# A change to a kernel

A Trainium2 kernel in raw Bass. Each change is traced through the code before it is run; then its result is given, and at the end why.

## The inputs

From the reference program:

~~~python
D_MODEL = 1024
BATCH = 1
SEQ = 1024
DEPTH = 1
N_HEADS = 8
HEAD_DIM = 64
ATT_WIDTH = N_HEADS * HEAD_DIM
PATTERNS = ((128, 1), (512, 4), (2048, 16))
SSM_GROUPS = 16
SSM_GROUP_CH = 16
SSM_WIDTH = SSM_GROUPS * SSM_GROUP_CH
SSM_STATE = 64
D_FF = 2048
CONV_W = 3
IN_WIDTH = 3 * ATT_WIDTH + SSM_WIDTH + 2 * D_MODEL
EPS = 1e-6
NEG_INF = -1e30
CHUNK = 128
A_GROUPS = 8
A_WIDTH = 512
A_HEAD = A_WIDTH // A_GROUPS
B_WIDTH = 512
CONV_WIDTH = 3
C_WIDTH = 512
POOL_WINDOWS = (2, 4, 8, 16)
C_GROUP = C_WIDTH // len(POOL_WINDOWS)
IN_TOTAL = 3 * A_WIDTH + 4 * B_WIDTH + 2 * C_WIDTH + 3 * D_MODEL
RMS_EPS = 1e-6
LN_EPS = 1e-5
_first_inputs = second_inputs
_narrow_inputs = second_inputs
_drawn_inputs = setup_inputs
def setup_inputs(seed=0):
    out = dict(first_inputs(seed))
    for name, value in second_inputs(seed + 1).items():
        if name != "x":
            out[name + "_2"] = value
    return out
def setup_inputs(seed=0):
    import zlib
    import numpy as np
    out = dict(_drawn_inputs(seed))
    spreads = {}
    factors = {'g_mix': 8.0,
     'b_gate': 8.0,
     'a_re': 64.0,
     'a_im': 46.8,
     'log_dt': 55.544,
     'b_re': 64.0,
     'b_im': 57.88,
     'c_re': 64.0,
     'c_im': 58.752,
     'b_glu': 8.0,
     'g_ffn': 5.034,
     'b_conv': 7.328}
    for name, (base, spread) in spreads.items():
        noise = np.random.default_rng([zlib.crc32(name.encode()), seed]).standard_normal(out[name].shape)
        drawn = base * np.exp(spread * noise) if base else spread * noise
        out[name] = __import__('jax').numpy.asarray(drawn.astype(out[name].dtype))
    for name, factor in factors.items():
        out[name] = (out[name] * factor).astype(out[name].dtype)
    return out
~~~

## The kernel

This version passes the check below. Parts that the changes do not touch are left out, as marked.

~~~python
from contextlib import ExitStack, contextmanager
import numpy as np
import concourse.bass as bass
from concourse import mybir
ACT = mybir.ActivationFunctionType
ALU = mybir.AluOpType
F32 = mybir.dt.float32
F32R = mybir.dt.float32r
P = 128
T = 1024
D = 1024
KD = D // P
HALF = 512
NB = 256
HEADS, HD = 8, 64
ATT = HEADS * HD
KA = ATT // P
# ... lines 18 to 28 left out
QB = T // P
# ... lines 30 to 34 left out
N_US, N_QKV, N_GATE, N_PROJ, N_OUT, N_FFN = 0, 1, 7, 15, 19, 23
# ... lines 36 to 55 left out
ADA_PARTS = ((0, 0, 4), (0, 4, 8), (1, 0, 8), (2, 0, 8), (3, 0, 8))
# ... lines 57 to 65 left out
def units_before(n):
    n -= blocks_before(n)
    return 2 * n if n <= N_PROJ else 30 + 4 * (n - N_PROJ) if n <= N_OUT else 2 * n + 8
def splits_before(n):
    return n - blocks_before(n)
# ... lines 71 to 74 left out
ROWS_A = dict(b_ada=48, g_mix=8, b_gate=16, g_ffn=8, b_conv=16, c=8, a_re=8, a_im=8, d_skip=2, b_glu=2,
# ... lines 76 to 78 left out
    at, out = 0, {}
# ... lines 80 to 83 left out
AHEAD = 3
# ... lines 85 to 90 left out
RAISED = """gate_read qkv_read o_ready proj_read out_read down_read y_ready pv f_ready pt0 sm_ready""".split()
# ... lines 92 to 121 left out
def build(nc, a, out):
    ctx = ExitStack()
    with ctx:
        base = -(-nc.sbuf_base // 512) * 512
        kib = 1024
        def at(name, shape, offset, dt=F32):
            return nc.alloc_sbuf_tensor_at(name, shape, dt, offset=base + offset)
# ... lines 129 to 135 left out
        raw = at("raw", [P, 2, KD, NB], 128 * kib)
# ... lines 137 to 147 left out
        mod = keep("mod", [P, 48])
# ... lines 149 to 216 left out
        v_st = at("v_st", [P, 2, QB, P], 120 * kib)
        bias = at("bias", [P, 2, T], 146 * kib + 512)
        ada_lo = at("ada_lo", [P, KD // 2, NB], 154 * kib + 512)
# ... lines 220 to 226 stand in the diff
        neg_max = at("neg_max", [P, 4], 207 * kib)
        den = at("den", [P, 2, QB], 207 * kib + 32)
        rden = at("rden", [P, 2, QB // 2], 207 * kib + 96)
# ... lines 230 to 232 left out
        o_h = at("o_h", [P, KA, T], 112 * kib, F32R)
        o_l = at("o_l", [P, KA, T], 160 * kib, F32R)
# ... lines 235 to 259 left out
        tiles = [(h, qb) for h in range(HEADS) for qb in range(QB - 1, -1, -1)]
        NT = len(tiles)
        NH = QB
        STAGED = 5
# ... lines 264 to 270 stand in the diff
            return sum(is_long(i) for i in range(t + 1))
        def shorts(t):
            return t + 1 - longs(t)
        def head_rows(h):
            return slice(HD * (h % 2), HD * (h % 2) + HD)
        def token_half(i):
            return slice(0, HALF) if i % 2 else slice(HALF, T)
        ps = ctx.enter_context(nc.psum_tensor("ps", [P, 4, T], F32))
# ... lines 279 to 286 left out
        qk_d = nc.dram_tensor("qk_scratch", [2 * KA, P, T], F32).ap()
# ... lines 288 to 294 left out
        names = """vec_in const_in late_in g_row_in dve act colt colt_read c_ready consts_ready tr
            h_ready h_out ada_done mod_ready mod_read sq_ready sq_used std_ready rstd_ready t_ready hi_ready
            u_ready w_high w_half w_split gemm us_ready gate_read s5_pe s5_dve s5_act s5_store u_in s5_load qkv_read staged s_ready sm_ready
            p_ready pt0 pt1 ptc0 ptc1 pv o_ready oh_ready ot_ready proj_read mix_ready mh_ready
            merged_ready out_read acc_ready silu_ready a_read v_read fh_ready f_ready down_read
            sums_ready ada_summed ada_half first_half gate_sig y_spill y_in head0 ptshort diag_ready wst_done wst_ready wst_masked v2_read vn_ready sg_done sg_read
            pooled pool_done cp_ready mc_ready m2_high m2_ready s5_in mod2_ready passed
# ... lines 302 to 305 left out
        def pair(name, n=2):
            return [ctx.enter_context(nc.semaphore(f"{name}{i}")) for i in range(n)]
        ada_in, w_in_, ws_in = pair("ada_in"), pair("w_in"), pair("ws_in")
        gate_out, gate_back = pair("gate_out"), pair("gate_back")
        qkv_out, head_in, bias_in, v_in = pair("qkv_out"), pair("head_in"), pair("bias_in"), pair("v_in")
        h_back, x2_back, row_out = pair("h_back"), pair("x2_back"), pair("row_out")
        x_in, dt_in = pair("x_in", QB // 2), ctx.enter_context(nc.semaphore("dt_in"))
        ada0_in, x2_out = pair("ada0_in", len(ADA_PARTS)), pair("x2_out")
# ... lines 314 to 332 left out
        def col_a(name, j=0, n=1):
            return cols_a[:, at_a[name] + j:at_a[name] + j + n]
        def col_b(name, j=0, n=1):
            return cols_b[:, at_b[name] + j:at_b[name] + j + n]
# ... lines 337 to 342 stand in the diff
            return slot(m)[:, HALF * (t % 2):HALF * (t % 2) + NB]
        def bank_of(n, name):
            i = 4 * (n % 2) + "abed".index(name)
# ... lines 346 to 394 left out
        def _(sp):
# ... lines 396 to 398 left out
            def ada_part_in(i):
                q, lo, hi = ADA_PARTS[i]
                for m, w in enumerate((ada_shift, ada_scale)):
                    col = slice(m * D + q * NB, m * D + q * NB + NB)
                    sp.dma_start(w[q][:, lo:hi, :], weights("w_ada", col, row=lo * P, k=hi - lo)).then_inc(ada0_in[i], 16)
            def first(k, col):
                sp.dma_start(raw[:, k, :, :], weights("w_in", bass.ds(col, NB))).then_inc(w_in_[k], 16)
            def first_chunks(lo, hi, done):
                sp.dma_start(raw[:, 0, lo:hi, :],
                             weights("w_in", bass.ds(3 * ATT, NB), row=lo * P, k=hi - lo)).then_inc(done, 16)
# ... lines 409 to 416 left out
            first(1, 0)
            for m, name in enumerate(("b_re", "b_im")):
                sp.dma_start(b_in[:, m], a[name][0].rearrange("(t g) n c -> (g n) t c", g=2)).then_inc(s["s5_in"], 16)
            for m, name in enumerate(("c_re", "c_im")):
# ... lines 421 to 424 left out
            sp.dma_start(h_d[0:KD - 2].rearrange("c p t -> p c t"), h_t[:, 0:KD - 2, :]).then_inc(s["h_out"], 16)
            for sem in [s[n] for n in RAISED] + gate_out:
                sp.sem_inc(sem, AHEAD)
# ... lines 428 to 437 stand in the diff
            def load_gate(m):
                load(N_GATE + m, (N_GATE + m) % 2, "w_in", 3 * ATT + SSM + m * NB)
# ... lines 440 to 480 left out
            def head(h):
                e, row = h % 2, slice(HD * (h % 2), HD * (h % 2) + HD)
                for half in range(2):
                    dst = slice(HD * half, HD * half + HD)
                    sp.dma_start(q2[dst, e, :].bitcast(F32), qk_d[h // 2, row, :]).then_inc(head_in[e], 16)
                    sp.dma_start(k_ll[dst, e, :].bitcast(F32), qk_d[KA + h // 2, row, :]).then_inc(head_in[e], 16)
            def head_bias(h):
                sp.dma_start(bias[:, h % 2, :], a["k_bias"][h]).then_inc(bias_in[h % 2], 16)
            def values_of(pair):
                sp.dma_start(v_st[:, pair % 2], v_d[:, :, P * pair:P * pair + P].rearrange("t p n -> p t n"))\
                  .then_inc(v_in[pair % 2], 16)
            def ada(b, half):
                sp.dma_start((ada_hi if half else ada_lo)[:],
                             weights("w_ada", bass.ds((N_ADA_EARLY + b) * NB, NB), row=half * D // 2, k=KD // 2))\
# ... lines 495 to 505 stand in the diff
            sp.wait_ge(s["s5_pe"], S5_PE["y_done"] + 1)
            sp.wait_ge(qkv_out[0], 16 * (KA // 2 + 1))
# ... lines 508 to 513 left out
            for half in range(2):
                ada(0, half)
# ... lines 516 to 521 left out
            load_gate(0)
            for k in range(2):
                sp.wait_ge(qkv_out[k], 16 * (KA + 1))
# ... lines 525 to 531 stand in the diff
                    sp.wait_ge(s["ada_half"], k)
                    ada(k, 0)
                if t % 4 == 2 and k < N_ADA - N_ADA_EARLY:
                    sp.wait_ge(s["ada_summed"], SUMMED + k)
# ... lines 536 to 547 stand in the diff
                        proj(m - KD)
                if t % 4 == 2:
                    sp.wait_ge(*beyond(rden_ready, t // 4 + 1))
                    sp.dma_start(rden_d[t // 4], rden[:, t // 4 % 2, :]).then_inc(rden_out[0], 16)
                if t % 4 == 3:
# ... lines 553 to 556 left out
                    sp.dma_start(over_den[head_rows(i // 2), :], rden_d[i].rearrange("p b -> (p b)").partition_broadcast(HD)).then_inc(rden_in[0], 16)
                if t == NT - 3:
                    sp.wait_ge(s["s_ready"], NT)
# ... lines 560 to 563 left out
                h = t // NH + 2
                if t % NH == 5 and h < HEADS:
                    sp.wait_ge(s["s_ready"], NH * (h - 1))
                    sp.wait_ge(s["sm_ready"], AHEAD + NH * (h - 1))
                    head(h)
                    head_bias(h)
            def gates(j):
                for th in range(2):
                    sp.wait_ge(gate_out[th], AHEAD + 16 * (KD + 2 * j + 2))
                for cg in range(2):
                    if j:
# ... lines 575 to 580 stand in the diff
            proj(3)
            for j in range(1, 4):
                gates(j)
# ... lines 584 to 597 left out
            def load_down(j):
                n, q = N_D + j, j // 4
                load(n, n % 2, "w_down", j % 4 * NB, row=q * W2, kc=K2)
            def f_store(p):
                for hl, done in enumerate((s["fh_ready"], s["f_ready"])):
# ... lines 603 to 610 left out
            for n in range(NF):
# ... lines 612 to 622 left out
                elif KIND[n] == "fa":
# ... lines 624 to 665 left out
            def load_unit(i):
# ... lines 667 to 671 left out
                else:
                    n = N_P + i - NS
                    load(n, n % 2, ("w_pa_2", "w_pb_2", "w_pc_2")[(i - NS) // 4], (i - NS) % 4 * NB, kc=K2)
# ... lines 675 to 684 left out
            def operand_out(x, c, n, rows, done, high, low):
                for hl, count in enumerate((high, low)):
# ... lines 687 to 736 left out
            def h_again(c):
                if c == 3:
                    sp.wait_ge(s["hs_sq"], 1)
                elif c > 3:
# ... lines 741 to 747 left out
            for m in range(2, 12):
                for c in {2: (0, 1, 2), 4: (3,), 5: (4, 5), 6: (6, 7)}.get(m, ()):
                    h_again(c)
                if m == 6:
                    sp.wait_ge(out_c, again(128))
                    sp.wait_ge(s["gemm"], base_p + 8)
                    for hl, x in enumerate((in2_h, in2_l)):
# ... lines 755 to 771 left out
            for i, (lo, hi) in enumerate(LAST_ROWS):
                sp.wait_ge(s["orow"], 2 * t + 1 + i)
                sp.dma_start(out[0, t * P:(t + 1) * P, lo:hi], o_row[:, t % 2, lo:hi]).then_inc(row_out[t % 2], 16)
# ... lines 775 to 777 left out
        def _(pool):
# ... lines 779 to 781 left out
            nc.gpsimd.memset(c_one[:], 0.0).then_inc(s["consts_ready"], 1)
            nc.gpsimd.memset(row_sum[:], 0.0).then_inc(s["consts_ready"], 1)
            pool.wait_ge(s["consts_ready"], 5)
# ... lines 785 to 791 stand in the diff
                if before is not None:
                    pool.wait_ge(s["gemm"], before)
                pool.sem_inc(s["passed"], 1)
                for half, done in enumerate((s["w_half"], s["w_split"])):
                    c = slice(half * kc // 2, (half + 1) * kc // 2)
                    nc.gpsimd.tensor_scalar(w_h[:, k, c, :], src[:, c, :], 1.0, None, ALU.mult).then_inc(s["w_high"], 1)
                    pool.wait_ge(s["w_high"], 2 * splits_before(n) + half + 1)
                    nc.gpsimd.tensor_tensor(w_l[:, k, c, :], src[:, c, :],
                                            w_h[:, k, c, :].bitcast(F32), ALU.subtract).then_inc(done, 1)
            def split_first():
                c = slice(0, 2)
                nc.gpsimd.tensor_scalar(w_h[:, 0, c, :], raw[:, 0, c, :], 1.0, None, ALU.mult).then_inc(w_first[0], 1)
                pool.wait_ge(*beyond(w_first, 1))
                nc.gpsimd.tensor_tensor(w_l[:, 0, c, :], raw[:, 0, c, :],
                                        w_h[:, 0, c, :].bitcast(F32), ALU.subtract).then_inc(w_first[0], 1)
            def split_half(n, half, high, done, lo=0):
                k, c = n % 2, slice(half * KD // 2 + lo, (half + 1) * KD // 2)
                nc.gpsimd.tensor_scalar(w_h[:, k, c, :], raw[:, k, c, :], 1.0, None, ALU.mult).then_inc(s["w_high"], 1)
                pool.wait_ge(s["w_high"], high)
                nc.gpsimd.tensor_tensor(w_l[:, k, c, :], raw[:, k, c, :],
                                        w_h[:, k, c, :].bitcast(F32), ALU.subtract).then_inc(done, 1)
            def late_half_first(n):
                pool.wait_ge(w_in_[n % 2], 16 * (n // 2 + 1))
                split_half(n, 1, 2 * splits_before(n) + 1, s["w_half"])
                pool.wait_ge(s["gemm"], units_before(n - 1))
                split_half(n, 0, 2 * splits_before(n) + 2, s["w_split"])
            def single(n, kc=KD, landed_ssm=None):
                split(n, n % 2, 16 * (n // 2 + 1), units_before(n - 1) if n >= 2 else None, kc, landed_ssm)
            stage_step = Steps(pool, s["staged"])
            def stage(h):
                e = h % 2
                own, other = slice(0, HD), slice(HD, P)
# ... lines 824 to 835 left out
            split_half(0, 0, 1, s["w_half"], lo=2)
            split_half(0, 1, 2, s["w_split"])
            pool.sem_inc(s["passed"], 1)
            pool.wait_ge(s["mod_read"], 4)
            for n in range(1, N_GATE - 1):
                single(n)
            stage(0)
            single(N_GATE - 1)
            stage(1)
            single(N_GATE)
            single(N_GATE + 1)
            for h in range(2, HEADS):
                stage(h)
                single(N_GATE + h)
            for j in range(4):
                single(N_PROJ + j, KA + 2, 16 * (j // 2 + 1))
# ... lines 852 to 855 left out
            def unit_weights(i):
                n = unit_of(i)
                w = raw[:, n % 2]
# ... lines 859 to 871 left out
                for o, x in enumerate((sum2[:], w11, sum1[:], w22, w21, w12, w12)):
# ... lines 873 to 879 left out
            def single_behind(n, m, i, kc):
                pool.wait_ge(s["prod_done"], NPRE * (i - 1) + (5 if m else 2))
                split(n, n % 2, 16 * (n // 2 + 1), None, kc)
# ... lines 883 to 916 left out
        def _(pe):
            def product_half(dst, k, cg, kc, high, low, th, kw=0, rest=None, each=None, base=0, after={}):
                tok = slice(HALF * th, HALF * th + HALF)
                for c in range(kc):
                    if rest is not None and c == kc // 2:
# ... lines 922 to 924 left out
                    for p, (w, x) in enumerate(((w_h, high), (w_h, low), (w_l, high))):
                        last = nc.tensor.matmul(dst[:, tok], w[:, k, kw + c, P * cg:P * cg + P], x[:, c, tok],
                                                start=(c == 0 and p == 0), stop=(c == kc - 1 and p == 2))
# ... lines 928 to 930 left out
            def product(dst, k, cg, kc, high, low, kw=0, rest=None, each=None):
                for th in range(2):
                    last = product_half(dst, k, cg, kc, high, low, th, kw, None if th else rest, None if th else each)
                return last
            def product_pair(slots, k, kc, high, low, ready, base=0, split=None, head=None, within={}):
                for c in range(kc):
# ... lines 937 to 942 left out
                    if split is not None and c == kc // 2:
# ... lines 944 to 949 left out
                    for i in range(4):
# ... lines 951 to 956 left out
                        for p, (w, x) in enumerate(((w_h, high), (w_h, low), (w_l, high))):
                            last = nc.tensor.matmul(slot(slots[cg])[:, tok], w[:, k, c, P * cg:P * cg + P], x[:, c, tok],
                                                    start=(c == 0 and p == 0), stop=(c == kc - 1 and p == 2),
# ... lines 960 to 974 left out
            def split_done(n):
                pe.wait_ge(s["w_split"], splits_before(n) + 1)
# ... lines 977 to 1081 left out
            def ada(dst, part):
                for cg in range(2):
                    last = nc.tensor.matmul(dst[:, cg:cg + 1], part[:, P * cg:P * cg + P], ones[:, 0:1], start=True, stop=True)
                return last
            def ada_rows(i):
                q, lo, hi = ADA_PARTS[i]
                pe.wait_ge(ada0_in[i], 32)
                for c in range(lo, hi):
                    for m, w in enumerate((ada_shift, ada_scale)):
# ... lines 1091 to 1094 left out
            def ada_columns(q):
# ... lines 1096 to 1102 left out
                last.then_inc(s["ada_done"], 1)
# ... lines 1104 to 1138 left out
            for j in range(3 * KA):
# ... lines 1140 to 1142 left out
            pe.wait_ge(s["qkv_read"], AHEAD + 6 * KA)
            def scores(t):
                h, qb = tiles[t]
                e = h % 2
                if t % NH == 0:
# ... lines 1148 to 1150 left out
                n = (qb + 1) * P
                for c0 in range(0, n, HALF):
                    w = min(HALF, max(2 * P, n - c0))
                    for k in (k_hh, k_ll):
                        last = nc.tensor.matmul(slot(t % 2)[:, c0:c0 + w], q2[:, e, P * qb:P * qb + P],
                                                k[:, e, c0:c0 + w], start=(k is k_hh), stop=(k is k_ll))
                last.then_inc(s["s_ready"], 1)
            def transposes(t):
                qb = tiles[t][1]
                src = prob_of(t)
# ... lines 1161 to 1163 left out
                for b in range(min(4, qb + 1)):
                    last = nc.tensor.transpose(slot(2)[:, P * b:P * b + P], src[:, P * b:P * b + P], ident[:])
                last.then_inc(s["pt0"], 1)
                if qb >= 4:
                    if t:
                        pe.wait_ge(s["ptc1"], longs(t) - 1)
                    for b in range(4, qb + 1):
                        last = nc.tensor.transpose(slot(2)[:, P * b:P * b + P], src[:, P * b:P * b + P], ident[:])
# ... lines 1172 to 1180 stand in the diff
                    pe.wait_ge(s["ptc0"], longs(t))
# ... lines 1182 to 1201 stand in the diff
            pe.wait_ge(s["s5_act"], S5_ACT["sig_ready"] + 1)
            gate_part(0)
            scores(2)
            pe.wait_ge(s["s5_dve"], S5_DVE["y_gated"] + 1)
            transposes(0)
            for t in range(NT):
                if t + 3 < NT:
                    scores(t + 3)
                if t + 1 < NT - 2:
# ... lines 1211 to 1221 stand in the diff
            for j in range(KA):
                split_done(N_PROJ + j)
                for cg in range(2):
                    if j:
                        pe.wait_ge(s["proj_read"], AHEAD + 2 * j + cg - 1)
                    elif cg:
                        pe.wait_ge(s["mod2_ready"], NT // 4)
                    product(slot(2 * cg + 1), (N_PROJ + j) % 2, cg, 2, ys_h, ys_l, kw=KA)
                    if j:
                        product(slot(2 * cg), (N_PROJ + j) % 2, cg, KA, o_h, o_l).then_inc(s["gemm"], 2)
                if j == 0:
                    for cg in range(2):
                        product(slot(2 * cg), N_PROJ % 2, cg, KA, o_h, o_l, each=None if cg else s["ot_ready"]).then_inc(s["gemm"], 2)
# ... lines 1235 to 1253 left out
            def seventh(n, o, bank, high, low, first, ready=None):
                pe.wait_ge(s["w7_done"], NPRE * n + o + 1)
                for c in range(KD // 2):
                    if ready is not None:
                        pe.wait_ge(s["t_low"], (16 if n >= NF else 0) + 4 * c + ready)
                    for p, (w, x) in enumerate(((w7_h, high), (w7_h, low), (w7_l, high))):
                        last = nc.tensor.matmul(bank_of(n, bank), w[:, SLOTS[o], c, :], x(c),
                                                start=(first and c == 0 and p == 0), stop=(c == KD // 2 - 1 and p == 2),
# ... lines 1262 to 1273 left out
            def unit(n, early=0):
# ... lines 1275 to 1277 left out
                elif NF <= n < NF + 2:
# ... lines 1279 to 1284 left out
                elif NF <= n < NF + 2:
# ... lines 1286 to 1291 left out
                elif NF <= n < NF + 2:
# ... lines 1293 to 1311 left out
            def spatial(n, c):
# ... lines 1313 to 1315 left out
                for t in range(QB):
                    for g in range(2):
                        grp = 2 * c + g
                        last = nc.tensor.matmul(extra_of(n)[HD * g:HD * g + HD, P * t:P * t + P],
                                                vg[:, t, HD * grp:HD * grp + HD], wst[:, grp, :], start=True, stop=True)
# ... lines 1321 to 1341 left out
            def down_half(dst, q, cg, k, th, rest=None, after={}):
                tok = slice(HALF * th, HALF * th + HALF)
                for c in range(K2):
# ... lines 1345 to 1347 left out
                    for p, (w, x) in enumerate(((w_h, high), (w_h, low), (w_l, high))):
# ... lines 1349 to 1370 left out
            for th in range(2):
                for u in range(4, KD):
                    n = N_D + 12 + u // 2
                    after = {}
                    if th == 0:
# ... lines 1376 to 1379 left out
                        if u % 2 == 0:
                            pe.wait_ge(s["w_half"], splits_before(n) + 1)
                    elif u == 4:
                        after[2] = lambda: statistics(acc, SQ_DOWN + 8, slot(0)[:, 0:4], 0)
                    elif u == 5:
# ... lines 1385 to 1485 left out
            def last_columns(t):
                pe.wait_ge(s["y_ready"], AHEAD + (5 if t < 2 else LAST_C + t - 1))
                for c in range(KD):
                    tok = slice(t * P, (t + 1) * P)
                    for p, (w, x) in enumerate(((w_h, act_h), (w_h, act_l), (w_l, act_h))):
# ... lines 1491 to 1510 left out
        def _(act):
# ... lines 1512 to 1541 left out
            def root(sums, th, src, row=0):
                act.wait_ge(s["sums_ready"], sums)
                A.activation(stat[:, row, 4 * th:4 * th + 4], src, ACT.Sqrt, scale=1.0 / D, bias=eps_rms[:])\
# ... lines 1545 to 1547 left out
            def norm_high(before, tok, buf, shift, after={}, first=None, place=None):
                for c in range(KD):
                    act.wait_ge(s["t_ready"], before + c + 1)
                    dst, src = act_h[:, c, tok], buf(c)
                    if first is not None and c == 0:
                        dst, src = act_h[:, c, first], src[:, first]
                    if place is not None:
                        A.activation(place(c), src, ACT.Identity, bias=shift(c) if shift else 0.0)
                    A.activation(dst, src, ACT.Identity, bias=shift(c) if shift else 0.0).then_inc(s["hi_ready"], 1)
# ... lines 1557 to 1560 left out
            A.activation(act_h[:, 0, 0:HALF], nrm[:, 0, 0:HALF], ACT.Identity, bias=mod[:, 0:1]).then_inc(s["head0"], 1)
            norm_high(0, slice(0, T), lambda c: nrm[:, c % 2, :], lambda c: mod[:, c:c + 1], {2 * q - 1: lambda q=q: ada_row_out(q) for q in range(1, 4)},
                      first=slice(HALF, T))
# ... lines 1564 to 1569 left out
            def qkv(j):
# ... lines 1571 to 1581 left out
                if j < 2 * KA:
                    act.dma_start(qk_d[j], qkv_st[:, k, :]).then_inc(qkv_out[k], 16)
                else:
                    b, h = j // 2 - KA, j % 2
# ... lines 1586 to 1606 left out
            def glu():
                for o in range(2):
                    act.wait_ge(s["s5_pe"], S5_PE["glu_done"] + o)
                    A.activation(sig[:, o, :], slot(2 + o), ACT.Sigmoid, bias=col_a("b_glu", o)).then_inc(s["s5_act"], 1)
# ... lines 1611 to 1616 left out
            for j in range(3 * KA):
# ... lines 1618 to 1620 left out
            def softmax(t):
                h, qb = tiles[t]
                n = (qb + 1) * P
                act.wait_ge(s["sm_ready"], AHEAD + t + 1)
                if t >= 2 * NH:
                    act.wait_ge(*beyond(rden_ready, t // 4 - 3))
                A.activation(prob_of(t)[:, 0:n], prob_of(t)[:, 0:n], ACT.Exp, scale=-1.0,
                             bias=neg_max[:, t % 4:t % 4 + 1], accum_out=den[:, h % 2, qb:qb + 1])\
                 .then_inc(s["p_ready"], 1)
            def transposed(t):
                qb = tiles[t][1]
                if qb >= 4:
# ... lines 1633 to 1640 stand in the diff
            def gate_logits(g):
                j, th = g // 2, g % 2
                if g >= 2:
                    act.wait_ge(gate_out[g % 2], AHEAD + 16 * (g // 2))
                if th:
                    act.wait_ge(s["gemm"], units_before(N_GATE) + j + 1)
                else:
                    act.wait_ge(s["first_half"], HALF_GATE + j + 1)
                A.activation(gate_st[:, g % 2, :], slot(3)[:, HALF:T], ACT.Identity, bias=col_a("b_gate", j))\
# ... lines 1650 to 1654 left out
            def o_high(c):
                act.wait_ge(*beyond(o_norm, 4 * c + 4))
                if c < 2:
                    act.wait_ge(s["s_ready"], NT)
                A.activation(o_h[:, c, :], o_raw[:, c, :], ACT.Copy).then_inc(s["oh_ready"], 1)
# ... lines 1660 to 1662 left out
            for t in range(NT):
                if t % 2 == 0 and t < NT - 2:
                    gate_logits(t // 2)
                if t + 1 < NT:
                    transposed(t + 1)
                if t + 2 < NT:
                    softmax(t + 2)
                if t % 2 and t < NT - 2:
                    gate_store(t // 2)
                if t >= NT - 3:
                    o_high(t - (NT - 3))
            gate_logits(NT // 2 - 1)
            gate_store(NT // 2 - 1)
# ... lines 1676 to 1693 left out
            def shift_ffn(c):
                return mod[:, 3 * KD + c:3 * KD + c + 1]
# ... lines 1696 to 1713 left out
            def weights_high(i, o):
                n = unit_of(i)
                w = raw[:, n % 2]
                w11, w12, w21, w22 = (w[:, k:KD:2, P * h:P * h + P] for h in range(2) for k in range(2))
                sum1, sum2 = sums_f if i < NF else sums_s
                src, need = ((sum2[:], 2), (w11, 0), (sum1[:], 2), (w22, 0), (w21, 3), (w12, 0), (w12, 4))[o]
# ... lines 1720 to 1724 left out
                elif i == NF:
# ... lines 1726 to 1728 left out
                A.activation(w7_h[:, SLOTS[o]], src, ACT.Copy).then_inc(s["w7_high"], 1)
# ... lines 1730 to 1738 left out
            def sums_high(phase, b):
                for j, i in enumerate(T_ORDER):
# ... lines 1741 to 1752 left out
            def conv_first(p, cg):
# ... lines 1754 to 1759 left out
                A.activation(r3[:, 2 + cg, :], r3[:, cg, :], ACT.Identity, scale=col_b("w_conv", c), bias=col_a("b_conv", c))\
# ... lines 1761 to 1878 left out
            def operands_high(x, c, dst, src):
# ... lines 1880 to 1883 left out
                A.activation(r3[:, dst, :].bitcast(F32R), r3[:, src, :], ACT.Copy).then_inc(s["op_high"], 1)
# ... lines 1885 to 1946 left out
        def _(dve):
# ... lines 1948 to 1962 left out
            def modulation_quarter(q):
                dve.wait_ge(s["ada_done"], q + 1)
                v.tensor_tensor(quarters(mod[:, 0:2 * KD])[:, :, q, :],
                                slot(2)[:, HALF + 4 * q:HALF + 4 * q + 4].rearrange("p (j s) -> p s j", s=2),
                                quarters(col_a("b_ada", 0, 2 * KD))[:, :, q, :], ALU.add).then_inc(s["mod_read"], 1)
                dve.wait_ge(s["mod_read"], q + 1)
                own = slice(2 * q, 2 * q + 2)
                v.scalar_tensor_tensor(gain[:, 0, own], mod[:, KD + 2 * q:KD + 2 * q + 2], 1.0,
                                       col_a("g_mix", 2 * q, 2), ALU.add, ALU.mult).then_inc(s["mod_ready"], 1)
# ... lines 1972 to 1999 left out
            def norm(before, tok, buf, g, shift, rstd, after={}, first=None, head=None, early=None):
# ... lines 2001 to 2011 left out
                for c in range(KD):
                    dve.wait_ge(s["hi_ready"], before + c + 1)
                    low, src, high = (part(c, x) for x in (act_l[:, c, tok], buf(c), act_h[:, c, tok].bitcast(F32)))
                    if shift is None:
                        ins = v.tensor_tensor(low, src, high, ALU.subtract)
                    else:
                        ins = v.scalar_tensor_tensor(low, src, shift(c), high, ALU.add, ALU.subtract)
# ... lines 2019 to 2029 left out
            def doubled(table, n, by):
# ... lines 2031 to 2033 left out
                for m, op in enumerate((ALU.subtract, ALU.add)):
# ... lines 2035 to 2039 left out
            def head_low():
                dve.wait_ge(s["head0"], 2)
                v.scalar_tensor_tensor(act_l[:, 0, h0], nrm[:, 0, h0], mod[:, 0:1], act_h[:, 0, h0].bitcast(F32),
# ... lines 2043 to 2048 left out
            def low(c, tok=slice(0, T)):
                dve.wait_ge(s["hi_ready"], c + 1)
                v.scalar_tensor_tensor(act_l[:, c, tok], nrm[:, c % 2, tok], mod[:, c:c + 1], act_h[:, c, tok].bitcast(F32),
# ... lines 2052 to 2086 left out
            for m, (x, y, op) in enumerate(((0, 1, ALU.subtract), (1, 0, ALU.add))):
# ... lines 2088 to 2101 left out
            for m, (x, y, op) in enumerate(((0, 1, ALU.subtract), (1, 0, ALU.add))):
# ... lines 2103 to 2150 left out
            for ch in range(2):
                dve.wait_ge(s["s5_load"], 16 * (CHUNK + 2))
                v.scalar_tensor_tensor(yg[:, ch, :], us[:, ch, :], col_a("d_skip", ch), yg[:, ch, :], ALU.mult, ALU.add)\
# ... lines 2154 to 2157 left out
            def smallest(t):
                h, qb = tiles[t]
                n = (qb + 1) * P
                dve.wait_ge(s["s_ready"], t + 1)
                if t % NH == 0:
# ... lines 2163 to 2166 left out
                v.tensor_tensor_reduce(out=prob_of(t)[:, 0:n], in0=slot(t % 2)[:, 0:n],
                                       in1=bias[:, h % 2, T - n:T], scale=-0.125, scalar=3e38,
                                       op0=ALU.add, op1=ALU.min,
# ... lines 2170 to 2192 stand in the diff
                if i >= 2:
                    dve.wait_ge(*beyond(rden_out, 16 * (i - 1)))
                v.reciprocal(rden[:, i % 2, :], den[:, h % 2, lo:lo + QB // 2]).then_inc(rden_ready[0], 1)
            def normalised(i):
# ... lines 2197 to 2203 stand in the diff
                for c in chunks:
                    w = (ada_hi if c >= KD // 2 else ada_lo)[:, c % (KD // 2), :]
                    if c % (KD // 2) == 0:
                        dve.wait_ge(ada_in[c // (KD // 2)], 16 * (k + 1))
                    if c == 0:
                        if k >= 2:
                            dve.wait_ge(s["ada_done"], ADA_DONE + k - 1)
# ... lines 2211 to 2216 left out
                    elif c == KD - 1:
# ... lines 2218 to 2226 left out
            def o_low(c):
                dve.wait_ge(s["oh_ready"], c + 1)
                if c < 3:
                    dve.wait_ge(s["pt0"], AHEAD + NT - 2 + c)
                v.tensor_tensor(o_l[:, c, :], o_raw[:, c, :], o_h[:, c, :].bitcast(F32), ALU.subtract).then_inc(s["ot_ready"], 1)
# ... lines 2232 to 2235 left out
            for k in range(2):
                dve.wait_ge(qkv_out[k], 16 * (KA + 2))
            for t in range(NT):
                if t + 3 < NT:
                    smallest(t + 3)
# ... lines 2241 to 2248 stand in the diff
                    normalised(t // 4 - 1)
                if t >= NT - 2:
                    o_low(t - (NT - 2))
            modulation_read(NT // 4 - 1)
            normalised(NT // 4 - 1)
            for c in range(2, KA):
# ... lines 2255 to 2257 left out
            dve.wait_ge(s["mod2_ready"], 16)
            v.scalar_tensor_tensor(gain[:, 1], mod[:, 4 * KD:5 * KD], 1.0, col_a("g_ffn", 0, KD), ALU.add, ALU.mult)\
             .then_inc(s["mod_ready"], 1)
            with step.loop(2, 4) as i:
                for b in range(2):
                    for cg in range(2):
                        c = 2 * b + cg
                        dve.wait_ge(s["gate_sig"], 4 * i + c + 1)
                        dve.wait_ge(s["gemm"], 8 * i + units_before(N_PROJ) + 4 * b + 2 * cg + 2)
# ... lines 2267 to 2276 left out
            def residual(c, th=None):
# ... lines 2278 to 2283 left out
                v.scalar_tensor_tensor(h_t[:, c, tok], slot(c % 4)[:, tok], mod[:, 2 * KD + c:2 * KD + c + 1], h_t[:, c, tok],
                                       ALU.mult, ALU.add).then_inc(s["out_read"], 1)
            def add_square(c, th=None):
# ... lines 2287 to 2290 left out
                src = sq[:, c % 2, tok] if c < 4 else slot(c % 4)[:, tok]
                v.tensor_tensor(acc[:, tok], acc[:, tok], src, ALU.add).then_inc(s["sq_used"], 1)
            def shift_ffn(c):
                return mod[:, 3 * KD + c:3 * KD + c + 1]
# ... lines 2295 to 2317 left out
            def token_sums(phase, b):
                first, x11, x12, x21, x22 = tsum_f[1], *(tsum_f[0][:, b, i, :] for i in range(4))
                t3, t4 = first[:, b, 1, :], first[:, b, 3, :]
# ... lines 2321 to 2328 left out
                for j, i in enumerate(T_ORDER):
# ... lines 2330 to 2387 left out
            for n in range(NF):
# ... lines 2389 to 2399 left out
                elif n in (2, 4):
# ... lines 2401 to 2403 left out
                elif kind == "fa":
# ... lines 2405 to 2522 left out
            def window_sums(c, levels):
# ... lines 2524 to 2531 left out
                for j in levels:
                    h = 2**j
                    src, dst = r3[:, 3 - j % 2 if j else c % 2, :], r3[:, 2 + j % 2, :]
                    step(v.tensor_copy(dst[:, 0:h], src[:, 0:h]))
                    step(v.tensor_tensor(dst[:, h:T], src[:, h:T], src[:, 0:T - h], ALU.add))
            def windows(c):
                x, src = r3[:, c % 2, :], r3[:, 2 + c % 2, :]
                step(v.tensor_tensor(src[:, 0:16], src[:, 0:16], inv[:, c, :], ALU.mult))
                step(v.scalar_tensor_tensor(x[:, 16:T], src[:, 16:T], 1.0 / WINDOWS[c], x[:, 16:T], ALU.mult, ALU.subtract))
                v.tensor_tensor(x[:, 0:16], src[:, 0:16], x[:, 0:16], ALU.subtract).then_inc(s["pooled"], 1)
# ... lines 2542 to 2725 left out
~~~

## The check

Each version is built for the chip and then run in the instruction-level simulator with its race detector on. The run must end, and the outputs must be finite and agree with the reference within bounds. A version can fail by a data race, a semaphore race, a deadlock, NaN or inf, wrong values, a read of memory that it has not written, or a refusal by the build. The simulator fills memory that was never written with NaN and refuses most reads of bytes that still belong to an earlier tile.

## Change 1, to the kernel above

~~~diff
--- before.py
+++ after.py
@@ -220,7 +220,7 @@
         ada_hi = at("ada_hi", [P, KD // 2, NB], 200 * kib)
         ada_parts = at("ada_part0", [P, NB], 158 * kib + 512), at("ada_part1", [P, NB], 206 * kib)
         prob = at("prob", [P, 3, T], 160 * kib)
-        prob_t = at("prob_t", [P, 2, T], 172 * kib)
+        prob_t = at("prob_t0", [P, 2, T], 172 * kib), at("prob_t1", [P, 2, T], 136 * kib)
         gate_st = at("gate_st", [P, 2, HALF], 180 * kib)
         o_raw = at("o_raw", [P, KA, T], 184 * kib)
         over_den = at("over_den", [P, HALF], 204 * kib)
@@ -264,7 +264,7 @@
         def prob_of(t):
             return prob[:, (t + 2) % 3, :]
         def prob_t_of(t):
-            return prob_t[:, t % 2, :]
+            return prob_t[t % 4 // 2][:, t % 2, :]
         def is_long(t):
             return tiles[t][1] >= 4
         def longs(t):
@@ -337,6 +337,8 @@
         def weights(name, col, n=NB, row=0, k=KD):
             w = a[name][0]
             return w[row:row + k * P, :].rearrange("(k p) n -> p k n", p=P)[:, :, col]
+        def raw_of(n):
+            return raw[:, 0 if N_GATE + 1 < n < N_PROJ + 2 else n % 2]
         def slot(i):
             return ps[:, i, :]
         def last_of(m, t):
@@ -428,10 +430,12 @@
             def load(n, k, name, col, row=0, kc=KD):
                 if N_F <= n - 2 < N_D or N_S <= n - 2 < N_P:
                     sp.wait_ge(s["w7_done"], NPRE * blocks_before(n - 1))
+                elif N_GATE + 1 < n < N_PROJ + 2:
+                    sp.wait_ge(s["w_split"], splits_before(n))
                 else:
                     sp.wait_ge(s["w_split"], splits_before(n - 1))
                 sp.sem_inc(s["passed"], 1)
-                sp.dma_start(raw[:, k, 0:kc, :],
+                sp.dma_start(raw_of(n)[:, 0:kc, :],
                              weights(name, bass.ds(col, NB), row=row, k=kc)).then_inc(w_in_[k], 16)
             def load_qkv(m):
                 load(N_QKV + m, (N_QKV + m) % 2, "w_in", m * NB)
@@ -495,11 +499,13 @@
                   .then_inc(ada_in[half], 16)
             def proj(j):
                 n = N_PROJ + j
-                sp.wait_ge(s["w_split"], n - 1)
+                sp.wait_ge(s["w_split"], n if j < 2 else n - 1)
+                if j == 2:
+                    sp.wait_ge(s["pv"], AHEAD + NT // 4)
                 sp.sem_inc(s["passed"], 1)
-                sp.dma_start(raw[:, n % 2, 0:KA, :],
+                sp.dma_start(raw_of(n)[:, 0:KA, :],
                              weights("w_proj_att", bass.ds(j * NB, NB), k=KA)).then_inc(w_in_[n % 2], 16)
-                sp.dma_start(raw[:, n % 2, KA:KA + 2, :],
+                sp.dma_start(raw_of(n)[:, KA:KA + 2, :],
                              weights("w_proj_ssm", bass.ds(j * NB, NB), k=2)).then_inc(ws_in[n % 2], 16)
             load_qkv(5)
             chunks_out()
@@ -525,7 +531,6 @@
             for pair in range(2):
                 values_of(pair)
             load_gate(1)
-            load_gate(2)
             for t in range(NT):
                 k = t // 4 + 1
                 if t % 4 == 1 and k < N_ADA - N_ADA_EARLY:
@@ -536,12 +541,12 @@
                     ada(k, 1)
                 if t in (NT // 4 + 1, NT // 2 + 1):
                     pair = t // (2 * NH) + 1
-                    sp.wait_ge(s["pv"], AHEAD + NH * (pair - 1))
+                    sp.wait_ge(s["pv"], AHEAD + NH // 2 * (pair - 1))
                     for k in range(2):
                         sp.wait_ge(qkv_out[k], 16 * (KA + 2))
                     values_of(pair)
-                m = t // NH + 3
-                if t % NH == 3:
+                m = t // NH + 2
+                if t % NH == 4:
                     if m < KD:
                         load_gate(m)
                     else:
@@ -575,6 +580,7 @@
                         sp.wait_ge(s["proj_read"], AHEAD + 2 * j + cg - 1)
                     for g in range(2):
                         sp.dma_start(gate_in[cg][:, g, :], gates_d[g * KD + 2 * j + cg]).then_inc(gate_back[cg], 16)
+            proj(2)
             sp.wait_ge(s["sm_ready"], AHEAD + NT)
             sp.wait_ge(s["ot_ready"], 2)
             gates(0)
@@ -785,7 +791,7 @@
             for m in range(2):
                 nc.gpsimd.memset(row_sum[2 * QUARTER * m:2 * QUARTER * (m + 1), m:m + 1], 1.0).then_inc(s["consts_ready"], 1)
             def split(n, k, landed, before=None, kc=KD, landed_ssm=None):
-                src = raw[:, k]
+                src = raw_of(n)
                 pool.wait_ge(w_in_[k], landed)
                 if landed_ssm:
                     pool.wait_ge(ws_in[k], landed_ssm)
@@ -1172,9 +1178,9 @@
                     last.then_inc(s["pt1"], 1)
             def modulation_columns(k):
                 pe.wait_ge(s["ada_summed"], SUMMED + k + 1)
-                ada(slot(3)[:, P:P + 2], ada_parts[k % 2]).then_inc(s["ada_done"], 1)
+                ada(slot(3)[:, 2 * P:2 * P + 2], ada_parts[k % 2]).then_inc(s["ada_done"], 1)
             def values(u):
-                t = 2 * u + 1
+                t = 4 * u + 3
                 h = tiles[t][0]
                 pair = h // 2
                 if is_long(t):
@@ -1182,20 +1188,21 @@
                     pe.wait_ge(s["ptc1"], longs(t))
                 else:
                     pe.wait_ge(s["ptshort"], shorts(t))
-                if t // (2 * NH) != (t - 2) // (2 * NH):
+                if u % 4 == 0:
                     pe.wait_ge(v_in[pair % 2], 16 * (pair // 2 + 1))
                 if u:
                     pe.wait_ge(s["o_ready"], AHEAD + 2 * u)
-                if u % 2:
-                    pe.wait_ge(s["mod2_ready"], u // 2)
-                elif u:
-                    modulation_columns(u // 2 - 1)
-                for b in range(tiles[2 * u][1] + 1):
-                    for i in range(2):
-                        if b <= tiles[2 * u + i][1]:
-                            last = nc.tensor.matmul(slot(3)[HD * i:HD * i + HD, 0:P],
-                                                    v_st[:, pair % 2, b, head_rows(h)], prob_t_of(2 * u + i)[:, P * b:P * b + P],
-                                                    start=(b == 0), stop=(b == tiles[2 * u + i][1]))
+                    if u > 1:
+                        pe.wait_ge(s["mod2_ready"], u - 1)
+                    modulation_columns(u - 1)
+                for j in range(2):
+                    first, second = 4 * u + 2 * j, 4 * u + 2 * j + 1
+                    for b in range(tiles[first][1] + 1):
+                        for i, tile in enumerate((first, second)):
+                            if b <= tiles[tile][1]:
+                                last = nc.tensor.matmul(slot(3)[HD * i:HD * i + HD, P * (1 - j):P * (1 - j) + P],
+                                                        v_st[:, pair % 2, b, head_rows(h)], prob_t_of(tile)[:, P * b:P * b + P],
+                                                        start=(b == 0), stop=(b == tiles[tile][1]))
                 last.then_inc(s["pv"], 1)
             for t in range(2):
                 scores(t)
@@ -1211,11 +1218,11 @@
                     gate_part(t + 1)
                 if t >= NT - 2:
                     gate_part(t)
-                if t % 2:
-                    values(t // 2)
+                if t % 4 == 3:
+                    values(t // 4)
                 if t + 1 < NT:
                     transposes(t + 1)
-            pe.wait_ge(s["o_ready"], AHEAD + NT)
+            pe.wait_ge(s["o_ready"], AHEAD + NT // 2)
             modulation_columns(NT // 4 - 1)
             pe.wait_ge(*beyond(y_back, 64))
             pe.wait_ge(s["gate_read"], AHEAD + 4 * KD)
@@ -1633,8 +1640,8 @@
                     act.wait_ge(s["pt1"], longs(t))
                 else:
                     act.wait_ge(s["pt0"], AHEAD + t + 1)
-                if t >= 2:
-                    act.wait_ge(s["pv"], AHEAD + t // 2)
+                if t >= 4:
+                    act.wait_ge(s["pv"], AHEAD + t // 4)
                 keys = slice(HALF if qb >= 4 else 0, (qb + 1) * P)
                 A.activation(prob_t_of(t)[:, keys], slot(2)[:, keys], ACT.Copy)\
                  .then_inc(s["ptc1"] if qb >= 4 else s["ptshort"], 1)
@@ -2170,23 +2177,23 @@
                                        accum_out=neg_max[:, t % 4:t % 4 + 1]).then_inc(s["sm_ready"], 1)
             def near_half(t):
                 dve.wait_ge(s["pt0"], AHEAD + t + 1)
-                if t >= 2:
-                    dve.wait_ge(s["pv"], AHEAD + t // 2)
+                if t >= 4:
+                    dve.wait_ge(s["pv"], AHEAD + t // 4)
                 v.tensor_copy(prob_t_of(t)[:, 0:HALF], slot(2)[:, 0:HALF]).then_inc(s["ptc0"], 1)
             def modulation_read(k):
                 lo = 2 * N_ADA_EARLY + 2 * k
                 dve.wait_ge(s["ada_done"], ADA_DONE + k + 1)
-                v.tensor_tensor(mod[:, lo:lo + 2], slot(3)[:, P:P + 2], col_a("b_ada", lo, 2), ALU.add)\
+                v.tensor_tensor(mod[:, lo:lo + 2], slot(3)[:, 2 * P:2 * P + 2], col_a("b_ada", lo, 2), ALU.add)\
                  .then_inc(s["mod2_ready"], 1)
             def read_values(u):
-                h = tiles[2 * u][0]
+                h, qb = tiles[4 * u]
                 dve.wait_ge(s["pv"], AHEAD + u + 1)
                 for i in range(2):
-                    qb = tiles[2 * u + i][1]
-                    v.tensor_copy(o_raw[head_rows(h), h // 2, P * qb:P * qb + P],
-                                  slot(3)[HD * i:HD * i + HD, 0:P]).then_inc(s["o_ready"], 1)
-                if u and u % 2 == 0:
-                    modulation_read(u // 2 - 1)
+                    o = o_raw[head_rows(h), h // 2, :].rearrange("c (g p) -> c g p", p=P)
+                    v.tensor_copy(o[:, qb - 2 - i:qb + 1 - i:2, :],
+                                  slot(3)[HD * i:HD * i + HD, 0:2 * P].rearrange("c (r p) -> c r p", p=P)).then_inc(s["o_ready"], 1)
+                if u:
+                    modulation_read(u - 1)
             def over_denominators(i):
                 h, lo = i // 2, 0 if i % 2 else QB // 2
                 dve.wait_ge(s["p_ready"], 4 * i + 4)
@@ -2197,7 +2204,7 @@
                 h = i // 2
                 x = o_raw[head_rows(h), h // 2, token_half(i)].rearrange("c (b p) -> c b p", p=P)
                 dve.wait_ge(*beyond(rden_in, 16 * (i + 1)))
-                dve.wait_ge(s["o_ready"], AHEAD + 4 * i + 4)
+                dve.wait_ge(s["o_ready"], AHEAD + 2 * i + 2)
                 v.tensor_tensor(x, x, over_den[head_rows(h), :].rearrange("c (p b) -> c b p", p=P), ALU.mult).then_inc(o_norm[0], 1)
             def ada_chunks(k, chunks):
                 part = ada_parts[k % 2][:]
@@ -2241,8 +2248,8 @@
                 ada_chunks(t // 4, ((0, 1, 2), (3, 4, 5), (6, 7), ())[t % 4])
                 if t % 4 == 2:
                     over_denominators(t // 4)
-                if t % 2:
-                    read_values(t // 2)
+                if t % 4 == 3:
+                    read_values(t // 4)
                 if t + 1 < NT and is_long(t + 1):
                     near_half(t + 1)
                 if t % 4 == 1 and t >= 4:
~~~

### Trace

1. Diff in order.
 - `prob_t` becomes two tensors, 172 KiB and 136 KiB, indexed by `t % 4 // 2`, then `t % 2`.
 - `raw_of(n)`: raw slot 0 for n = 9..16, else n % 2.
 - `load`, `proj`: new `w_split` thresholds; `proj(2)` waits on `pv`.
 - `load_gate(2)` and later weight loads move one step later (`t % NH == 4`, m = t//NH + 2); `proj(2)` is issued after the loop. `values_of` waits on the rescaled `pv`.
 - `split` reads `raw_of(n)`.
 - PE: modulation columns move to slot(3) columns 256:258; `values(u)` covers four tiles in columns 0:256; modulation runs for every u ≥ 1.
 - PE tail: `o_ready` threshold becomes AHEAD + NT//2.
 - ACT and DVE copies wait on `pv` at AHEAD + t//4.
 - DVE: `read_values(u)` makes two strided copies, then `modulation_read(u-1)` for u ≥ 1; `normalised` is rescaled.

2. Memory. `raw` is [P,2,8,256] fp32 = 16 KiB, 128..144 KiB; raw[:,1] is 136..144. `prob_t1` is 2*1024*4 = 8 KiB, 136..144, exactly raw[:,1]. `prob_t0` stays at 172..180.
 Blocks 7 and 8 use slots 1 and 0; blocks 9..16 use slot 0; block 17 uses slot 1.

3. Could `prob_t1` be written before Pool finishes reading block 7 from raw[:,1]? Its first writers are the copies of tile 2, after `transposes(2)`. PE issues that after gate_part(0), (1) and (2). The body of `gate_part` is left out, but a full-K product of block 7 needs both split halves, whose last event is `w_split` = 8. The printed lines show no violation.

4. Could a slot-0 load overwrite unread weights?
 - n=9: `w_split` ≥ splits_before(9) = 9, so split 8 is done.
 - n=14: ≥ 14, split 13 done.
 - proj(0), n=15: ≥ 15. proj(1), n=16: ≥ 16, split 15 done.
 - proj(2), n=17, slot 1: `w_split` ≥ 16 and `pv` ≥ AHEAD+16, the last `values(15)`.
 - proj(3), n=18: ≥ 17, split 16 done.
 `w_in_[n % 2]` still counts 16*(n//2+1), and two loads on one parity never overlap before the first is split. No overwrite.

5. Can SP block the cycle? With NT = 64, load_gate(2) at t=4 needs split 8, which needs `gemm` ≥ 14, already past. At t=12, n=10 needs split 9: stage(2), whose head was issued at t=5, and `gemm` ≥ 16, reached at gate part 7. At t=44, n=14 needs split 13, so `gemm` ≥ 24, PE near t=38. At t=52, proj(0) needs split 14: head(7) was issued at t=45 and `gemm` ≥ 26 comes near PE t=46. At t=60, proj(1) needs split 15 and `gemm` ≥ 28, near t=54. None depends on a later SP item. proj(2) waits for `values(15)`, which needs nothing behind it on SP.

6. `v_st`: at t=17, pair 2 waits for `pv` AHEAD+4; pair 0 is tiles 0..15, u=0..3, so 4 is right. At t=33, pair 3 waits AHEAD+8, u=4..7. `values` waits on `v_in` at u = 0, 4, 8, 12, the first group of each pair. These counts agree.

7. Reuse of `prob_t`: tile t shares its place with t-4. Tile 4 waits `pv` AHEAD+1, after values(0); tile 63 waits AHEAD+15, after values(14), which read tile 59. Each group is all long (qb 7..4) or all short (3..0), so `ptc0`/`ptc1` or `ptshort` at t=4u+3 covers all four. Closed.

8. PSUM accumulation in bank 6. For one j, i=0 writes partitions 0..63 and i=1 writes 64..127. The Trainium skill's PSUM page says first_mm clears bits per bank × quadrant and leaves data, so the interleaved groups are independent. j=1 starts after j=0 ends and clears only bits; j=0 data in columns 128:256 stays, as do modulation columns 256:258. No sum is lost.

9. Strided copies. u=0: qb=7, i=0 slice 5:8:2 gives blocks 5, 7; PSUM r=0 is j=1 (tile 2, qb 5), r=1 is tile 0 (qb 7). i=1 slice 4:7:2 gives 4, 6, from tiles 3 and 1. u=1: qb=3 gives 1, 3 and 0, 2. u=15 is the same with h=7. DVE may read PSUM and write SBUF. `normalised(i)` needs AHEAD+2i+2, both copies of group i. Correct.

10. `o_high(2)` overwrites v_st slot 0 at 120 KiB after `o_norm` 12, hence `o_ready` AHEAD+24, after values(11), the last group of pair 2. `o_low(3)` writes 172..176 KiB after the loop, when DVE has already waited for the last `pv`. Both close.

11. Modulation columns, first trips. values(1): `o_ready` ≥ AHEAD+2, no modulation read precedes, PE writes k=0. DVE read_values(1): copies, then `modulation_read(0)`, `mod2_ready` = 1. values(2): `o_ready` ≥ AHEAD+4 and `mod2_ready` ≥ 1, then PE writes k=1. Middle, u=8: `mod2_ready` ≥ 7 covers modulation_read(6), made in read_values(7). Last in the loop, u=15: `mod2_ready` ≥ 14, PE writes k=14. Each is ordered.

12. Tail. After `values(15)` PE runs `pe.wait_ge(s["o_ready"], AHEAD + NT // 2)`, i.e. AHEAD+32, then `modulation_columns(15)`. Does this order it after DVE's read of k=14? DVE in read_values(15) issues two copies, whose increments bring `o_ready` to AHEAD+32, and only then `modulation_read(14)`, reading slot(3)[:, 256:258]. The `o_ready` wait is therefore satisfied before that read.

13. Does another wait cover it? `modulation_columns(15)` also waits `ada_summed` ≥ SUMMED+16. The chunks of k=15 are issued at t=60, 61, 62; at t=63 the chunk list is empty, and that call still precedes read_values(15). So this wait does not follow the read either. `mod2_ready` ≥ 15 is waited nowhere between `values(15)` and the write; PE's later wait on 16 comes after it. In the old loop, values(31) waited on `mod2_ready` ≥ 15, and read_values(31) had no modulation read; the new cadence removed that cover.

14. Consequence: PE writes columns 256:258 of bank 6, all 128 partitions, while DVE may be reading the same bytes. The skill's PSUM page calls a TensorE write against a VectorE read in one bank × quadrant a collision, with no arbitration. Column 14 of the modulation could also receive block 15's values.

15. Ranking: the raw-slot alias, the load order and the PSUM groups close. The tail has a write and a read of the same PSUM bytes on two engines with no semaphore between them, on every schedule. The forecast is a data race at `modulation_columns(NT//4-1)` against `modulation_read(14)`.

Verdict before the run: it fails with a data race (chance of passing: 5 in 100).

### Result

The version failed with a data race.

~~~text
PsumBankConflict: PSUM bank conflict (core 0): PE WRITE(ps) and the earlier DVE READ(ps) both use PSUM bank 6, partitions 0-31, and nothing orders them: the earlier instruction is DVE instruction #533 and engine PE is only synchronized with DVE instructions through #532.
Prior Instruction I-17427 : DVE TensorTensor wait:S[ada_done]>=19 out=[dt.float32@mod_60_set+44:[[48, 128], [1, 2]]] in=[dt.float32@ps_set+3328:[[4096, 128], [1, 2]], dt.float32@cols_a_58_set+44:[[128, 128], [1, 2]]] op=AluOpType.add  update:S[mod2_ready]++1
Current Instruction I-5927 :  PE Matmult wait:S[ada_summed]>=16 out=[dt.float32@ps_set+3328:[[4096, 128], [1, 1]]] in=[dt.float32@ones_57_set:[[128, 128], [1, 1]], dt.float32@ada_part1_136_set:[[256, 128], [1, 128]]] start_tensor_calc=True stop_tensor_calc=True tile_size=(128, 128) tile_position=(0, 0) 
~~~

## Trying a fix

Steps 12 and 13 found it. PE's write with `ada_summed` >= 16 is `modulation_columns(15)`; DVE #533, which waits `ada_done` >= 19 and writes mod+44, is `modulation_read(14)`. Both use ps+3328, column 256 of slot 3. PE must wait for `mod2_ready` at 15.

~~~diff
--- before.py
+++ after.py
@@ -1224,4 +1224,5 @@
                     transposes(t + 1)
             pe.wait_ge(s["o_ready"], AHEAD + NT // 2)
+            pe.wait_ge(s["mod2_ready"], NT // 4 - 1)
             modulation_columns(NT // 4 - 1)
             pe.wait_ge(*beyond(y_back, 64))
~~~

The fifteenth `mod2_ready` increment comes from the reported DVE read, so PE's write now follows it. That read needs only `pv` and `ada_done` from `values(15)`, already issued, so no cycle appears. The loop's other modulation writes wait for u - 1 already, and the product in slot 3 waits for 16. The remaining risk is a fault hidden behind this one, likely in left-out lines around the raw half at 136 KiB or the later weight loads. Chance of passing: 88 in 100.

The patched version passed the check.

The pass confirms that PE's last modulation write now follows DVE's read of block 14. The added wait cures the fault with no more order than needed, and keeps the whole change. The patched version was not run on a chip. The forecast's "The loop's other modulation writes wait for u - 1 already" is false at u = 1: `if u > 1` skips that wait, and no earlier modulation read needs it.

## Why change 1 failed

The deciding rule is in the message and in the Trainium skill's PSUM page: engines sharing a bank × quadrant must be ordered. Before the change, `values(31)` waited on `mod2_ready` at 15, and no modulation read followed in `read_values(31)`. That page reports PSUM_COLLISION and wrong read data when such accesses overlap, so a chip is exposed to harm too; not run there.

The trace in hindsight. The trace's forecast was right. Steps 12 and 13 decided it.

Step 1 is false in "move one step later": `load_gate(3)` went from t = 3 to t = 12, nine steps. Step 14 is false in "Column 14 of the modulation": block 14 fills two columns, `mod[:, 44:46]`. Neither touches the finding.

Step 3 rested on the left-out body of `gate_part`, and the PE positions in step 5 ("near t=38", "near t=54") rested on it too. The patched version keeps those parts unchanged, so its pass settles the raw-slot and load-order doubts for the check. The trace named no second fault, and the run showed none.

To carry over. When reads are regrouped so that a second PSUM read follows the copies that raise a semaphore, check each tail write outside the loop: it must be ordered after the last read by another engine in that bank and those quadrants, by a count that this read raises or one that implies it has finished. A count raised by the copies before the read does not do that.
